# A change to a kernel

A Trainium2 kernel in Tile. Each change is traced through the code before it is run; then its result is given, and at the end why.

## The inputs

From the reference program:

~~~python
D_MODEL = 1024
BATCH = 1
SEQ = 128
DEPTH = 2
DEC_BATCH = 1
DEC_SEQ = 128
PAST_LEN = 128
GRID_W = 64
N_BRANCH = 4
BRANCH_W = D_MODEL // N_BRANCH
CHUNK = 64
Q_BLOCK = 128
D_FF = 2816
N_MOD = 9
RMS_EPS = 1e-6
A_N = 64
A_HEADS = BRANCH_W // A_N
A_W = A_HEADS * A_N
A_LORA_W = 64
A_LORA_A = 64
A_LORA_G = 160
A_GN_EPS = 64e-5
A_SIZES = (A_W, A_W, A_W, A_LORA_W, A_LORA_W, A_LORA_A, A_LORA_A, A_LORA_G)
A_COLS = 3 * A_W + 2 * A_LORA_W + 2 * A_LORA_A + A_LORA_G
B_HEADS = 4
B_DK = BRANCH_W // (2 * B_HEADS)
B_DV = BRANCH_W // B_HEADS
B_LORA = 16
GLA_TAU = 16.0
B_QK = B_HEADS * B_DK
B_V = B_HEADS * B_DV
B_SIZES = (B_QK, B_QK, B_V, B_LORA, B_LORA, B_V)
B_COLS = 2 * B_QK + 2 * B_V + 2 * B_LORA
C_HEADS = 4
C_DK = BRANCH_W // C_HEADS
C_DV = BRANCH_W // C_HEADS
CONV_W = 3
C_QKV = C_HEADS * (2 * C_DK + C_DV)
C_V = C_HEADS * C_DV
C_SIZES = (C_QKV, C_V, C_HEADS, C_HEADS, C_HEADS, C_HEADS)
C_COLS = C_QKV + C_V + 4 * C_HEADS
D_HD = 64
~~~

The reference program's inputs, by name, type and shape:

~~~text
x_prompt: float32 [1, 128, 1024]
x_sample: float32 [1, 128, 1024]
c: float32 [1, 1024]
cache_attn_k: float32 [1, 2, 128, 2, 64]
cache_attn_v: float32 [1, 2, 128, 2, 64]
state_rwkv: float32 [1, 2, 2, 4, 64, 64]
state_gla: float32 [1, 2, 2, 4, 32, 64]
state_delta: float32 [1, 2, 2, 4, 64, 64]
c_ctx: float32 [1024]
norm_g: float32 [2, 3, 1024]
w_mod: float32 [2, 1024, 9216]
b_mod: float32 [2, 9216]
ffn_w_in: float32 [2, 2, 1024, 5632]
ffn_w_out: float32 [2, 2, 2816, 1024]
w_in: float32 [2, 1024, 7632]
rwkv_mu: float32 [2, 1184]
rwkv_w0: float32 [2, 2, 256]
rwkv_w_up: float32 [2, 2, 64, 256]
rwkv_a0: float32 [2, 2, 256]
rwkv_a_up: float32 [2, 2, 64, 256]
rwkv_g_up: float32 [2, 160, 256]
rwkv_k_k: float32 [2, 256]
rwkv_k_a: float32 [2, 256]
rwkv_r_k: float32 [2, 4, 64]
rwkv_ln_g: float32 [2, 256]
rwkv_ln_b: float32 [2, 256]
gla_alpha_up: float32 [2, 2, 16, 128]
gla_alpha_b: float32 [2, 2, 128]
gla_norm_g: float32 [2, 64]
delta_conv: float32 [2, 3, 768]
delta_a_log: float32 [2, 2, 4]
delta_dt_bias: float32 [2, 2, 4]
delta_norm_g: float32 [2, 64]
attn_q_norm: float32 [2, 64]
attn_k_norm: float32 [2, 64]
w_branch: float32 [2, 4, 256, 1024]
w_out: float32 [2, 1024, 1024]
final_norm_g: float32 [1024]
~~~

## The kernel

This version passes the check below. Parts that the changes do not touch are left out, as marked.

~~~python
from contextlib import ExitStack
import math
import ml_dtypes
import numpy as np
import concourse.bass as bass
from concourse import mybir
F32 = mybir.dt.float32
F32R = mybir.dt.float32r
BF16 = mybir.dt.bfloat16
AF = mybir.ActivationFunctionType
ALU = mybir.AluOpType
AX = mybir.AxisListType
PSUM = bass.MemoryType.PSUM
DRAM = bass.MemoryType.DRAM
DEPTH = 2
# ... lines 16 to 19 left out
RAW_BUFS, HI_BUFS = 3, 4
# ... lines 21 to 23 left out
def constants():
# ... lines 25 to 34 left out
    wg = []
    for d in range(2):
        cols = []
        for l in LVLS:
            blk = (t // (2 * l)) * (2 * l)
            up = (t % (2 * l)) >= l
# ... lines 41 to 47 left out
        wg.append(np.concatenate([suf] + cols + [inc], 1))
    si = np.arange(128)[:, None] % 32
    ti = np.arange(32)[None, :]
    ms = [2.0 * f(si == ti)]
    t16 = np.arange(16)[None, :]
    for d in range(2):
        for l in (16, 8, 4, 2, 1):
            tt = (t16 // l) * 2 * l + t16 % l + (l if d == 0 else 0)
            su = (si % (2 * l)) >= l
            ms.append(f((si // (2 * l) == tt // (2 * l)) & (su if d else ~su)))
    parts["gmask"] = np.concatenate(ms, 1)
    parts["hsel"] = f(s // 32 == np.arange(4)[None, :])
    ch = np.arange(128) % 64
    ax, half, fr = ch // 32, (ch // 16) % 2, ch % 16
    tok = np.arange(128)
    pos = np.where(ax[:, None] == 0, tok[None, :] // 64, tok[None, :] % 64).astype(np.float32)
    inv = (1.0 / (np.float32(10000.0) ** (np.arange(0, 32, 2, dtype=np.float32) / np.float32(32)))).astype(np.float32)
    ang = (pos * inv[fr][:, None]).astype(np.float32)
    parts["cos"] = f(np.cos(ang))
    parts["sin"] = f(np.sin(ang)) * np.where(half == 0, -1.0, 1.0).astype(np.float32)[:, None]
    parts["perm"] = f((s ^ 16) == t)
    off, o = {}, 0
    for k, v in parts.items():
        off[k] = (o, v.shape[1])
        o += v.shape[1]
    return (np.ascontiguousarray(np.concatenate(list(parts.values()), 1)), off,
            np.concatenate(wg, 1).astype(ml_dtypes.bfloat16))
CONSTS, COFF, CONSTB = constants()
class Net:
    def __init__(self, ctx, tc, ia, oa, dbg=None):
        self.tc, self.nc, self.ia, self.oa, self.dbg = tc, tc.nc, ia, oa, dbg or {}
        nc = self.nc
        E = ctx.enter_context
        self.cp = E(tc.tile_pool(name="cp", bufs=1))
        self.raw = E(tc.tile_pool(name="raw", bufs=RAW_BUFS))
        self.hl = E(tc.tile_pool(name="hl", bufs=HI_BUFS))
        self.hp = E(tc.tile_pool(name="hp", bufs=1))
        self.sm = E(tc.tile_pool(name="sm", bufs=2))
        self.ps = E(tc.tile_pool(name="ps", bufs=2, space=PSUM))
        self.pw = E(tc.tile_pool(name="pw", bufs=3, space=PSUM))
# ... lines 88 to 97 stand in the diff
        self.zb = self.cp.tile([1, 512], BF16, name="zb")
        nc.gpsimd.memset(self.zb, 0.0)
        self.cols = {}
    def col(self, v):
        if v not in self.cols:
            t = self.cp.tile([128, 1], F32, name=f"col{len(self.cols)}")
# ... lines 104 to 108 left out
    def wkt(self, name="wk"):
        return self.pw.tile([128, 512], F32, tag="wk", name=name)
    def act(self, out, in_, func, bias=0.0, scale=1.0, accum=None):
        kw = {} if accum is None else {"accum_out": accum}
        if isinstance(bias, float) and bias != 0.0:
            p0 = out.base_partition() if hasattr(out, "base_partition") else 0
            bias = self.col(bias)[p0:p0 + out.shape[0]]
        self.nc.scalar.activation(out, in_, func, bias=bias, scale=scale, **kw)
# ... lines 117 to 127 left out
    def tr(self, out, in_):
        p0 = in_.base_partition()
        n = in_.shape[0]
        self.nc.tensor.transpose(out, in_, self.ident[p0:p0 + n, p0:p0 + n])
    def split(self, hi, lo, src):
        self.act(hi, src, AF.Copy)
# ... lines 134 to 137 left out
    def wload(self, srcs, nk, nc_):
        raw = self.raw.tile([128, 1088], F32, tag="raw", name="raw")
        rv = raw[:, :nk * nc_].rearrange("p (k c) -> p k c", k=nk)
        for o, v in srcs:
            self.nc.sync.dma_start(out=rv[:, :, o:o + v.shape[2]], in_=v)
        def part(k0, n):
# ... lines 144 to 146 left out
            self.split(hi[:, :w], lo[:, :w], raw[:, k0 * nc_:k0 * nc_ + w])
            return [p[:, :w].rearrange("p (k c) -> p k c", k=n) for p in (hi, lo)]
        return part
    def gemm(self, out2, wview, nkc, xhi, xlo, step=4, ncol=256, segs=None):
        k0 = 0
        nm = (ncol + 127) // 128
        while k0 < nkc:
# ... lines 154 to 159 left out
            for kk in range(0, nk, 2):
                n2 = min(2, nk - kk)
                wh, wl = part(kk, n2)
                for m in range(nm):
                    o = out2[:, m * 256:(m + 1) * 256]
                    sl = slice(m * 128, (m + 1) * 128)
                    for k in range(n2):
                        kc = k0 + kk + k
                        self.mm(o, wh[:, k, sl], xhi[:, kc, :], start=(kc == 0 and m == 0), stop=False)
                        self.mm(o, wh[:, k, sl], xlo[:, kc, :], start=False, stop=False)
# ... lines 170 to 211 stand in the diff
            self.ts(d[:, 20:24], P[:, 10:14], 0.5, None, ALU.mult)
            self.ts(d[:, 24:26], P[:, 16:18], 0.5, None, ALU.mult)
# ... lines 214 to 230 stand in the diff
        nc.gpsimd.memset(self.cT, 0.0)
        self.act(self.cT[:, :, 0:2], self.G[:, 0:16].rearrange("p (s k) -> p k s", s=2), AF.Silu)
        self.mod = [self.cp.tile([128, 72, 2], F32, name=f"mod{l}") for l in range(DEPTH)]
    def mod_part(self, pool, l, q):
        nc = self.nc
        w = self.ia["w_mod"][l].rearrange("(k p) c -> p k c", p=128)
        na = 2 if q < 4 else 1
        acc = self.py.tile([128, 512], F32, tag="y", name="acc")
        for k in range(8):
            for a in range(na):
                raw = pool.tile([128, 1024], F32, tag="mraw", name="mraw", bufs=6)
                c0 = q * 2048 + a * 1024
                nc.sync.dma_start(out=raw[:, :1024], in_=w[:, k, c0:c0 + 1024])
                for j in range(4):
                    self.mm(acc[32 * j:32 * j + 32, 256 * a:256 * a + 256], self.cT[:, k, :],
                            raw[:, 256 * j:256 * j + 256], k == 0 and a == 0, k == 7 and a == na - 1)
                yield
        row = pool.tile([128, 512], F32, tag="mrow", name="modrow", bufs=2)
        nc.vector.tensor_copy(row[:, :256 * na], acc[:, :256 * na])
        p = self.py.tile([128, 512], F32, tag="y", name="acct")
        for c in range(2 * na):
            self.tr(p[:, c * 128:(c + 1) * 128], row[:, c * 128:(c + 1) * 128])
        for a in range(na):
            v = p[:, 256 * a:256 * a + 256].rearrange("p (c j e) -> p j c e", c=2, j=4)[:, :, :, 0:2]
            k0 = 16 * q + 8 * a
            b = self.bm[l][:, k0:k0 + 8].rearrange("p (j c) -> p j c", j=4).unsqueeze(3)
# ... lines 257 to 259 left out
    def fill(self, n):
        tc = self.tc
        tc.cur_priority += PRIO
        for _ in range(n):
# ... lines 264 to 266 left out
    def modcols(self, l, i):
        P, _ = self.P[l]
# ... lines 269 to 292 left out
    def adaln(self, l, i):
# ... lines 294 to 296 left out
        with self.tc.tile_pool(name="ad", bufs=1) as ap:
# ... lines 298 to 305 left out
    def ffn(self, l, w, i, parts):
# ... lines 307 to 312 left out
        with self.tc.tile_pool(name="zp", bufs=1) as zp:
# ... lines 314 to 339 left out
    def brow(self, pool, ap1, n, name, off=0, tile=None):
        if tile is None:
            tile = pool.tile([128, n], F32, name=name)
            off = 0
        self.nc.sync.dma_start(out=tile[:, off:off + n], in_=ap1.partition_broadcast(128))
        return tile
# ... lines 346 to 354 left out
    def t(self, tag, shape, dtype=F32, name=None, bufs=None):
        return self.mx.tile(shape, dtype, tag=tag, name=name or tag, bufs=bufs)
    def mixing(self, l):
# ... lines 358 to 360 left out
        with self.tc.tile_pool(name="mx", bufs=1) as mx:
# ... lines 362 to 381 left out
    def brow(self, tile, off, n, ap1):
        self.nc.sync.dma_start(out=tile[:, off:off + n], in_=ap1.partition_broadcast(128))
# ... lines 384 to 399 left out
    def proj_a(self, l):
        P, d = self.P[l]
# ... lines 402 to 416 left out
    def proj_c(self, l):
        P, _ = self.P[l]
# ... lines 419 to 443 left out
    def proj_t(self, l):
# ... lines 445 to 447 left out
        self.VD = self.t("VD", [128, 2, 128])
        self.SC = self.t("SC", [128, 2, 16])
        pt = [self.mmt("pT"), self.mmt("pT")]
        for k0 in range(0, 8, 2):
            part = self.wload([(0, w[:, k0:k0 + 2, B0 + 256:B0 + 512]), (256, w[:, k0:k0 + 2, D0 + 384:D0 + 512]),
                               (384, w[:, k0:k0 + 2, C0 + 1024:C0 + 1040])], 2, 400)
            for k in range(2):
                kc = k0 + k
                wh, wl = part(k, 1)
                for s in range(2):
                    o = pt[s][:, :400]
                    xh, xl = hhi[:, kc, s * 128:(s + 1) * 128], hlo[:, kc, s * 128:(s + 1) * 128]
                    self.mm(o, xh, wh[:, 0], start=(kc == 0), stop=False)
                    self.mm(o, xl, wh[:, 0], start=False, stop=False)
                    self.mm(o, xh, wl[:, 0], start=False, stop=(kc == 7))
        for s in range(2):
            self.act(self.VB[:, s], pt[s][:, 0:256], AF.Copy)
            nc.vector.tensor_copy(self.VD[:, s], pt[s][:, 256:384])
            nc.vector.tensor_copy(self.SC[:, s], pt[s][:, 384:400])
    def proj_b(self, l):
# ... lines 468 to 472 left out
        self.act(self.QB[:, 0], pv[:, 0], AF.Copy, scale=32 ** -0.5)
        self.act(self.QB[:, 1], pv[:, 1], AF.Copy)
        self.SRB = self.proj_gate(B0 + 544, "SRB")
    def proj_d(self, l):
        w, (hhi, hlo) = self.win, self.h
        self.QD = self.t("QD", [128, 2, 3, 128])
# ... lines 479 to 481 left out
        for s in range(2):
            self.act(self.QD[:, s, 0:2], pv[:, s], AF.Copy)
        p = self.mmt("pD")
        self.gemm(p, w[:, :, D0 + 256:D0 + 384], 8, hhi, hlo, ncol=128)
        self.act(self.QD[:, :, 2], p[:, :256].rearrange("p (s t) -> p s t", s=2), AF.Copy)
    def rwkv_front(self, l):
        nc, ia, C = self.nc, self.ia, self.C
        P, dv = self.P[l]
        PA = self.PA
        r, k, v = PA[:, 0:2], PA[:, 2:4], PA[:, 4:6]
# ... lines 492 to 513 stand in the diff
        for d in range(2):
            p = self.wkt()
            for s in range(2):
                self.mm(p[:, 256 * s:256 * s + 256], th[64 * d:64 * d + 64, s], wup[64 * d:64 * d + 64], True, True)
            self.tt(sg[:, :, 256 * d:256 * d + 256], p.rearrange("p (s c) -> p s c", s=2),
                    w0[:, 256 * d:256 * d + 256].unsqueeze(1).to_broadcast([128, 2, 256]), ALU.add)
# ... lines 520 to 522 left out
        for d in range(2):
            p = self.wkt()
            for c in range(2):
                self.mm(p[:, 256 * c:256 * c + 256], aup[64 * d:64 * d + 64, 128 * c:128 * c + 128],
# ... lines 527 to 533 left out
        for c in range(2):
            self.ts(krv[:, c], k[:, c], P[:, 14 + c:15 + c], None, ALU.mult)
# ... lines 536 to 542 left out
        self.VA = VA = self.t("VA", [128, 2, 256])
        p = self.wkt()
        for s in range(2):
            for c in range(2):
# ... lines 547 to 557 stand in the diff
        self.ts(sgd[0:32, 1], sgd[0:32, 1], 0.5, 0.5, ALU.mult, ALU.add)
        p = self.wkt()
        for c in range(2):
            o = p[:, 256 * c:256 * c + 256]
            self.mm(o, gup[:, 0, 128 * c:128 * c + 128], sgd[:, 0], True, False)
            self.mm(o, gup[0:32, 1, 128 * c:128 * c + 128], sgd[0:32, 1], False, True)
        self.gA = self.t("gA", [128, 512])
        self.act(self.gA, p, AF.Copy)
        self.SA = SA = self.t("S", [128, 4, 2, 4, 128], name="SA")
# ... lines 567 to 572 left out
        for d in range(2):
            wr = C["wr_f"] if d == 0 else C["wr_b"]
            masks = C["lt_le"] if d == 0 else C["gt_ge"]
            strict = masks[:, 0:128].unsqueeze(1).to_broadcast([128, 2, 128])
            incl = masks[:, 128:256].unsqueeze(1).to_broadcast([128, 2, 128])
# ... lines 578 to 580 left out
            em = self.t("em", [128, 2, 1], bufs=2)
            el = self.t("el", [128, 2, 1], bufs=2)
# ... lines 583 to 605 left out
            S0s = self.t("S0s", [128, 2, 128])
            self.tt(S0s, S0T[:, 2 * d:2 * d + 2], em.to_broadcast([128, 2, 128]), ALU.mult)
            for s in range(2):
                sd = 2 * s + d
                def prod(j, e):
                    p = self.wkt()
                    rows = slice(64 * e, 64 * e + 64)
# ... lines 613 to 658 left out
    def gather(self, S, sd, d):
# ... lines 660 to 662 left out
        for b in range(4):
            rows = slice(32 * b, 32 * b + 32)
# ... lines 665 to 670 left out
    def inverse(self, S):
        nc = self.nc
        d2 = self.dr.tile([4, 16, 32, 32], F32, tag="d2", name="d2")
        L = self.t("a4", [64, 32, 32], name="Lb")
        nc.sync.dma_start(out=L, in_=self.d1.rearrange("b y s t -> (b y) s t"))
        T = self.t("b4", [64, 32, 32], name="Tb")
        nc.gpsimd.memset(T, 0.0)
        nc.gpsimd.memset(T.rearrange("p a b -> p (a b)")[:, 0:1024:33], 1.0)
        for j in range(31):
# ... lines 680 to 682 left out
            a = L[:, j, j + 1:32].unsqueeze(1).to_broadcast([64, n, m])
            b = T[:, 0:n, j:j + 1].to_broadcast([64, n, m])
            self.tt(tv, a, b, ALU.mult)
            self.tt(T[:, 0:n, j + 1:32], T[:, 0:n, j + 1:32], tv, ALU.subtract)
        nc.sync.dma_start(out=d2.rearrange("b y s t -> (b y) s t"), in_=T)
        TA = self.t("TA", [128, 16, 32])
        for b in range(4):
            nc.sync.dma_start(out=TA[32 * b:32 * b + 32], in_=d2[b].rearrange("y s t -> s y t"))
        TB = self.t("GB", [128, 2, 4, 32], name="TB")
# ... lines 692 to 694 left out
    def solve(self, S, U, sd, d):
        flat = lambda r: U[r, sd].rearrange("p h v -> p (h v)")
        for n in range(4):
            i = n if d == 0 else 3 - n
            rows = slice(32 * i, 32 * i + 32)
            if d == 0 and n:
                p = self.wkt("sv")
                for h in range(4):
                    self.mm(p[rows, 64 * h:64 * h + 64], S[0:32 * i, sd, 0, h, 32 * i:32 * i + 32], U[0:32 * i, sd, h],
                            True, True)
                self.tt(flat(rows), flat(rows), p[rows, 0:256], ALU.subtract)
            p = self.wkt("sv")
            for h in range(4):
                T = self.TA[rows, 4 * sd + h] if d == 0 else self.TB[rows, sd // 2, h]
                self.mm(p[rows, 64 * h:64 * h + 64], T, U[rows, sd, h], True, True)
            self.act(flat(rows), p[rows, 0:256], AF.Copy)
            if d == 1 and i:
                left = slice(0, 32 * i)
                p = self.wkt("sv")
                for h in range(4):
# ... lines 715 to 725 stand in the diff
        UA, SA = self.UA, self.SA
        for s in range(2):
            for d in range(2):
                sd = 2 * s + d
# ... lines 730 to 732 left out
                if s == 0:
                    p = self.wkt()
                    for c in range(2):
                        o = p[:, 128 * c:128 * c + 128]
# ... lines 737 to 743 stand in the diff
        p = self.wkt()
        self.mm(p, C["bo"], y, True, True)
        self.stt(y, p, -1.0 / 64, y, ALU.mult, ALU.add)
        rs = self.t("rsn", [128, 512])
# ... lines 748 to 751 left out
        for c in range(2):
            self.ts(o[:, c], yv[:, c], P[:, 38 + c:39 + c], P[:, 40 + c:41 + c], ALU.mult, ALU.add)
# ... lines 754 to 756 left out
    def ymix(self, m, y):
        self.dump("y" + "ABCD"[m], y)
        hi = self.t("yhi", [128, 2, 256], F32R, bufs=2)
        lo = self.t("ylo", [128, 2, 256], F32R, bufs=2)
        self.split(hi, lo, y.rearrange("p c s t -> p c (s t)"))
        self.Y = getattr(self, "Y", {})
        self.Y[m] = (hi, lo)
    def delta_front(self, l):
        nc, ia, C = self.nc, self.ia, self.C
# ... lines 766 to 781 stand in the diff
        VC = big[:, 2048:2560].rearrange("p (s c) -> p s c", s=2)
        rs = self.t("c4", [128, 1024], name="rsC")
        self.headnorm(QC[:, 0:2].rearrange("p c s t -> p (c s t)"), rs[:, 0:512], 512, 1.0, 1e-6, post=math.log(0.125))
        self.headnorm(QC[:, 2:4].rearrange("p c s t -> p (c s t)"), rs[:, 512:1024], 512, 1.0, 1e-6)
# ... lines 786 to 790 left out
        for s in range(2):
            for c in range(2):
                o = s * 256 + c * 128
                self.tr(p[:, o:o + 128], QC[:, 4 + c, s])
        nc.vector.tensor_copy(VC, p.rearrange("p (s c) -> p s c", s=2))
        self.KT = self.t("S0s", [128, 256], name="KT")
        p = self.wkt()
        for c in range(2):
            self.tr(p[:, 128 * c:128 * c + 128], KQ[:, 0, c, 0])
# ... lines 800 to 804 left out
        self.act(ea, ab[:, 0:8], AF.Exp)
        gx = self.t("gx", [128, 2, 8])
        gl = self.t("gl", [128, 2, 8])
        self.tt(gx, self.SC[:, :, 8:16], ab[:, 8:16].unsqueeze(1).to_broadcast([128, 2, 8]), ALU.add)
# ... lines 809 to 812 left out
        self.stt(gl, gl, -1.0, ea.unsqueeze(1).to_broadcast([128, 2, 8]), ALU.mult, ALU.mult)
        self.wfin = w = self.t("wfin", [128, 8])
        p = self.wkt()
        self.mm(p[:, 0:4], C["gt_ge"][:, 0:128], gl[:, 0, 0:4], True, True)
        self.mm(p[:, 4:8], C["lt_le"][:, 0:128], gl[:, 0, 4:8], True, True)
# ... lines 818 to 838 left out
        for s in range(2):
            DM = []
            for d in range(2):
# ... lines 842 to 848 left out
                bm = self.t("w2", [128, 4, 128], name="bm")
                self.tt(bm, inc, be[:, s, 4 * d:4 * d + 4].unsqueeze(2).to_broadcast([128, 4, 128]), ALU.mult)
                self.tt(dm, dm, bm, ALU.mult)
                DM.append(dm)
            eh = lambda ap, e: ap.rearrange("p (c e) t -> p c e t", e=2)[:, :, e]
            for e in range(2):
                rows = slice(64 * e, 64 * e + 64)
                pg = self.wkt("pg")
                for c in range(2):
                    self.mm(pg[:, 256 * c:256 * c + 256], KQ[rows, s, c, 0], KQ[rows, s, c].rearrange("p j t -> p (j t)"),
# ... lines 859 to 865 left out
            for d in range(2):
# ... lines 867 to 869 left out
                else:
                    p = self.wkt()
                    for c in range(2):
                        self.mm(p[:, 128 * c:128 * c + 128], EK[:, d, c, 0], S0[:, d, c], True, True)
                        self.mm(self.yC[:, 256 + 128 * c:384 + 128 * c], S0[:, d, c], EK[:, d, c, 1], False, False)
                    self.tt(U, VC[:, s], p[:, 0:256], ALU.subtract)
    def delta_back(self, l):
        P, dv = self.P[l]
        UD, SD = self.UD, self.SD
        for s in range(2):
            for d in range(2):
# ... lines 881 to 884 left out
                if s == 0:
                    wu = self.t("kd", [128, 4, 64], name="wu")
                    self.tt(wu, UD[:, sd], self.wfin[:, 4 * d:4 * d + 4].unsqueeze(2).to_broadcast([128, 4, 64]), ALU.mult)
                    p = self.wkt()
# ... lines 889 to 895 stand in the diff
        rs = self.t("rsn", [128, 512])
        self.headnorm(yp, rs, 512, 1.0 / 64, 1e-6)
        y = self.t("yo", [128, 2, 2, 128])
        yv = yp.rearrange("p (s c t) -> p c s t", s=2, c=2)
        rv = rs.rearrange("p (s c t) -> p c s t", s=2, c=2)
        for c in range(2):
            self.stt(y[:, c], yv[:, c], gcol, rv[:, c], ALU.mult, ALU.mult)
        self.tt(y, y, sr.rearrange("p (c s t) -> p c s t", c=2, s=2), ALU.mult)
        self.ymix(m, y)
    def gla(self, l):
# ... lines 906 to 924 stand in the diff
        for s in range(2):
            self.mm(p[:, 256 * s:256 * s + 256], self.PA[32:64, 9, s], up[32:64], True, True)
        self.tt(la.rearrange("p (s c) -> p s c", s=2), p.rearrange("p (s c) -> p s c", s=2),
                ab.unsqueeze(1).to_broadcast([128, 2, 256]), ALU.add)
# ... lines 929 to 933 left out
        for i, tag in enumerate(("w1a", "w1b", "w1c")):
            b = self.t(tag, [128, 512], BF16, name=f"la{i}")
            self.act(b, la, AF.Copy)
            if i < 2:
                self.tt(la, la, b, ALU.subtract)
            lp.append(b)
        yB = self.py.tile([128, 512], F32, tag="y", name="yB")
        self.mm(yB, self.zb[:, 0:128], self.zb, True, False)
        gmask = C["gmask"]
        for s in range(2):
            qx = self.t("kd", [128, 4, 128], name="qx")
            for h in range(4):
                self.act(qx[:, h], q[:, s], AF.Identity, scale=C["hsel"][:, h:h + 1])
            AT = self.t("kka", [128, 4, 128], name="AT")
            Dg = self.t("Dg", [128, 4, 32])
            zqq = self.t("S0T", [128, 2, 4, 64], name="zqq")
# ... lines 950 to 953 left out
            self.tt(Dg, p[:, 0:128].rearrange("p (h t) -> p h t", h=4),
                    gmask[:, 0:32].unsqueeze(1).to_broadcast([128, 4, 32]), ALU.mult)
            Zs = []
            o = 1 if s == 0 else 0
            for d in range(2):
                c0 = 1152 * d + (0 if s == 0 else 128)
                Z = self.t("cd"[d] + "4", [128, 8, 128], name="Z")
# ... lines 961 to 972 left out
                for i, lv in enumerate(LVLS):
# ... lines 974 to 976 left out
                    kv = half(Z[:, o + i])[:, su]
# ... lines 978 to 982 left out
                    if lv == 64:
# ... lines 984 to 986 left out
                        self.act(AT[s0:s0 + 64, :, t0:t0 + 64], p[s0:s0 + 64, 0:256].rearrange("p (h t) -> p h t", h=4),
                                 AF.Copy)
# ... lines 989 to 995 left out
                    else:
# ... lines 997 to 1002 left out
                        self.tt(X, pc[:, 64 * g:64 * g + 64].rearrange("p (h t) -> p h t", h=4),
                                gmask[:, m0:m0 + 16].unsqueeze(1).to_broadcast([128, 4, 16]), ALU.mult)
# ... lines 1005 to 1007 left out
            for b in range(4):
                r = slice(32 * b, 32 * b + 32)
                self.act(AT[r, :, 32 * b:32 * b + 32], Dg[r], AF.Copy)
            for h in range(4):
                self.mm(self.yhead(yB, s, h), self.VB[:, s, 64 * h:64 * h + 64], AT[:, h], False, False)
            for d in range(2):
                if s == 1:
                    for c in range(2):
                        self.mm(yB[:, 256 + 128 * c:384 + 128 * c], S0[:, d, c], Zs[d][:, 7], False, False)
                else:
                    p = self.wkt()
                    self.tr(p[:, 0:128], Zs[d][:, 0])
                    kt = self.t("ktB", [128, 128])
                    nc.vector.tensor_copy(kt, p[:, 0:128])
                    p = self.wkt()
# ... lines 1023 to 1031 stand in the diff
        nc, ia, C = self.nc, self.ia, self.C
        P, dv = self.P[l]
        QD = self.QD
        rs = self.t("c4", [128, 768], name="rsD")
        qf = QD.rearrange("p s c t -> p (s c t)")
        self.headnorm(qf, rs, 768, 1.0 / 64, 1e-6)
# ... lines 1038 to 1057 stand in the diff
        bc = lambda nm: C[nm].unsqueeze(1).to_broadcast([128, 3, 128])
        self.tt(rot, p[:, 0:384].rearrange("p (c t) -> p c t", c=3), bc("sin"), ALU.mult)
        self.tt(QD[:, 1], QD[:, 1], bc("cos"), ALU.mult)
        self.tt(QD[:, 1, 0:2], QD[:, 1, 0:2], rot[:, 0:2], ALU.add)
        self.tt(KK[:, 128:256], QD[:, 1, 2], rot[:, 2], ALU.add)
        yD = self.t("S0T", [128, 2, 2, 128], name="yoD")
        for s in range(2):
            nk = 1 + s
            Pm = self.t("e4", [128, 4, 256], name="Pm")
            st = self.t("pst", [128, 3, 4], bufs=2)
            for n in range(2):
                p = self.wkt()
                rows = slice(64 * n, 64 * n + 64)
                kt = QD[rows, 0, 2] if s == 0 else KK[rows]
                for g in range(2):
                    self.mm(p[:, 256 * g:256 * g + 128 * nk], QD[rows, s, g], kt, True, True)
                pv = p.rearrange("p (g t) -> p g t", g=2)[:, :, :128 * nk]
                nc.vector.tensor_reduce(st[:, 0, 2 * n:2 * n + 2], pv, AX.X, ALU.max)
                self.ts(st[:, 1, 2 * n:2 * n + 2], st[:, 0, 2 * n:2 * n + 2], -0.125, None, ALU.mult)
                for g in range(2):
                    h = 2 * n + g
                    self.act(Pm[:, h, :128 * nk], pv[:, g], AF.Exp, scale=0.125, bias=st[:, 1, h:h + 1],
                             accum=st[:, 2, h:h + 1])
            nc.vector.reciprocal(st[:, 0], st[:, 2])
            self.tt(Pm[:, :, :128 * nk], Pm[:, :, :128 * nk], st[:, 0].unsqueeze(2).to_broadcast([128, 4, 128 * nk]),
                    ALU.mult)
            PT = []
            for kb in range(nk):
                p = self.wkt()
                for h in range(4):
                    self.tr(p[:, 128 * h:128 * h + 128], Pm[:, h, 128 * kb:128 * kb + 128])
                pt = self.t("m1", [128, 4, 128], name="PT", bufs=2)
                self.act(pt, p.rearrange("p (h t) -> p h t", h=4), AF.Copy)
                PT.append(pt)
            vs = [self.VD[:, 0]] if s == 0 else [cv, self.VD[:, 1]]
# ... lines 1093 to 1102 left out
    def branch(self, l, m, first=False):
        w, (hhi, hlo) = self.win, self.h
        yhi, ylo = self.Y[m]
        wb = self.ia["w_branch"][l, m].rearrange("(k p) c -> p k c", p=128)
        for j in range(4):
            th = self.t("th", [128, 2, 256], bufs=2)
# ... lines 1109 to 1121 left out
    def merge_out(self, l):
        ghi = self.t("big10", [128, 8, 256], F32R, name="ghi")
        glo = self.t("S", [128, 8, 256], F32R, name="glo")
# ... lines 1125 to 1127 left out
        wo = self.ia["w_out"][l].rearrange("(k p) c -> p k c", p=128)
# ... lines 1129 to 1131 left out
            self.residual(p, j, ga)
    def finish(self):
        nc = self.nc
        ctx = ExitStack()
# ... lines 1136 to 1185 stand in the diff
~~~

## The check

Each version is built for the chip and then run in the instruction-level simulator with its race detector on. The run must end, and the outputs must be finite and agree with the reference within bounds. A version can fail by a data race, a semaphore race, a deadlock, NaN or inf, wrong values, a read of memory that it has not written, or a refusal by the build. The simulator fills memory that was never written with NaN and refuses most reads of bytes that still belong to an earlier tile. Tile gives a tile its slot at its first write; tiles of one tag take their slots in the order in which the code first writes them, while other ready work may be reordered; a deadlock over slots is found when the kernel is built.

## Change 1, to the kernel above

~~~diff
--- before.py
+++ after.py
@@ -88,10 +88,9 @@
         self.py = E(tc.tile_pool(name="py", bufs=3, space=PSUM))
         self.dr = E(tc.tile_pool(name="dr", bufs=2, space=DRAM))
         cst = self.cp.tile([128, CONSTS.shape[1]], F32, name="cst")
-        nc.sync.dma_start(out=cst, in_=ia["consts"])
+        self.cst = cst
         self.C = {k: cst[:, o:o + n] for k, (o, n) in COFF.items()}
         self.wg = self.cp.tile([128, CONSTB.shape[1]], BF16, name="wg")
-        nc.sync.dma_start(out=self.wg, in_=ia["constb"])
         self.ident = self.C["ident"]
         self.ones = self.cp.tile([128, 128], F32, name="ones")
         nc.gpsimd.memset(self.ones, 1.0)
@@ -170,42 +169,19 @@
                         self.mm(o, wl[:, k, sl], xhi[:, kc, :], start=False,
                                 stop=(kc == nkc - 1 and m == nm - 1))
             k0 += nk
-    def load_rows(self, items, name):
-        nc = self.nc
-        r = self.raw.tile([128, 1088], F32, tag="raw", name="rows")[:, 0:128]
-        nc.gpsimd.memset(r, 0.0)
-        for row, c, v in items:
-            nc.sync.dma_start(out=r[row:row + v.shape[0], c:c + v.shape[1]], in_=v)
-        p = self.wkt()
-        self.tr(p[:, :128], r)
-        o = self.cp.tile([128, 128], F32, name=name)
-        nc.vector.tensor_copy(o, p[:, :128])
-        return o
     def params_g(self):
-        ia = self.ia
-        r2 = lambda ap: ap.rearrange("(n w) -> n w", w=128)
-        self.P, self.bm = [], []
-        self.G = self.load_rows([(0, 0, r2(ia["c_ctx"])), (8, 0, ia["c"].rearrange("o (n w) -> (o n) w", w=128)),
-                                 (16, 0, r2(ia["final_norm_g"]))], "prm_g")
-        self.bm = [self.load_rows([(0, 0, r2(ia["b_mod"][l]))], f"bm{l}") for l in range(DEPTH)]
+        self.G = self.cp.tile([128, 24 + 72 * DEPTH], F32, name="prm_g")
+        self.nc.sync.dma_start(out=self.G, in_=self.ia["pk_g"])
+        self.nc.sync.dma_start(out=self.ident, in_=self.ia["consts"][:, 0:128])
+        self.bm = [self.G[:, 24 + 72 * l:96 + 72 * l] for l in range(DEPTH)]
+    def consts(self):
+        self.nc.sync.dma_start(out=self.cst[:, 128:], in_=self.ia["consts"][:, 128:])
+        self.nc.sync.dma_start(out=self.wg, in_=self.ia["constb"])
     def params(self):
-        ia = self.ia
-        r2 = lambda ap: ap.rearrange("(n w) -> n w", w=128)
-        one = lambda ap: ap.unsqueeze(0)
         self.P = []
         for l in range(DEPTH):
-            it = [(0, 0, ia["rwkv_mu"][l, 0:1152].rearrange("(n w) -> n w", w=128)),
-                  (9, 0, one(ia["rwkv_mu"][l, 1152:1184])),
-                  (10, 0, ia["rwkv_a0"][l].rearrange("d (n w) -> (d n) w", w=128)),
-                  (14, 0, r2(ia["rwkv_k_k"][l])), (16, 0, r2(ia["rwkv_k_a"][l])),
-                  (18, 0, ia["rwkv_r_k"][l].rearrange("(n a) w -> n (a w)", a=2)),
-                  (20, 0, ia["delta_conv"][l].rearrange("d (n w) -> (d n) w", w=128)),
-                  (38, 0, r2(ia["rwkv_ln_g"][l])), (40, 0, r2(ia["rwkv_ln_b"][l])),
-                  (46, 0, ia["norm_g"][l].rearrange("d (n w) -> (d n) w", w=128))]
-            for i, nm in enumerate(("gla_norm_g", "delta_norm_g", "attn_q_norm", "attn_k_norm")):
-                for j in range(2):
-                    it.append((42 + i, 64 * j, one(ia[nm][l])))
-            P = self.load_rows(it, f"prm{l}")
+            P = self.cp.tile([128, PRM], F32, name=f"prm{l}")
+            self.nc.sync.dma_start(out=P, in_=self.ia["pk_p"][l])
             d = self.cp.tile([128, 32], F32, name=f"drv{l}")
             self.ts(d[:, 0:10], P[:, 0:10], -1.0, 1.0, ALU.mult, ALU.add)
             self.ts(d[:, 10:20], P[:, 0:10], 0.5, None, ALU.mult)
@@ -214,17 +190,9 @@
             self.ts(d[:, 26:28], P[:, 42:44], 0.5, None, ALU.mult)
             self.P.append((P, d))
     def load_x(self):
-        nc = self.nc
         self.xT = self.cp.tile([128, 8, 256], F32, name="xT")
-        for s, nm in enumerate(("x_prompt", "x_sample")):
-            for h in range(2):
-                xt = self.raw.tile([128, 1088], F32, tag="raw", name="raw")
-                nc.scalar.dma_start(out=xt[:, :512], in_=self.ia[nm][0, :, h * 512:(h + 1) * 512])
-                p = self.wkt()
-                for k in range(4):
-                    self.tr(p[:, k * 128:(k + 1) * 128], xt[:, k * 128:(k + 1) * 128])
-                nc.vector.tensor_copy(self.xT[:, 4 * h:4 * h + 4, s * 128:(s + 1) * 128],
-                                      p.rearrange("p (k t) -> p k t", k=4))
+        for h in range(2):
+            self.nc.scalar.dma_start(out=self.xT[:, 4 * h:4 * h + 4], in_=self.ia["pk_x"][:, 4 * h:4 * h + 4])
     def cond(self):
         nc = self.nc
         self.cT = self.cp.tile([128, 8, 32], F32, name="cT")
@@ -492,22 +460,16 @@
         flat = lambda ap: ap.rearrange("p s t -> p (s t)")
         wup = self.t("w1a", [128, 256], name="wup")
         aup = self.t("w1b", [128, 256], name="aup")
-        nc.sync.dma_start(out=wup, in_=ia["rwkv_w_up"][l].rearrange("d j c -> (d j) c"))
-        nc.sync.dma_start(out=aup, in_=ia["rwkv_a_up"][l].rearrange("d j c -> (d j) c"))
         gs = self.t("e4", [128, 4, 256], name="gs")
         gup, sgd = gs[:, 0:2], gs[:, 2:4]
-        nc.sync.dma_start(out=gup[:, 0], in_=ia["rwkv_g_up"][l, 0:128])
-        nc.sync.dma_start(out=gup[0:32, 1], in_=ia["rwkv_g_up"][l, 128:160])
         w0 = self.t("w2", [128, 512], name="w0")
-        for d in range(2):
-            self.brow(w0, 256 * d, 256, ia["rwkv_w0"][l, d])
-        S0 = self.t("S0", [128, 4, 128], name="S0A")
-        nc.gpsimd.memset(S0, 0.0)
-        for d in range(2):
-            for h in range(4):
-                e = h % 2
-                nc.sync.dma_start(out=S0[64 * e:64 * e + 64, 2 * d + h // 2, 64 * e:64 * e + 64],
-                                  in_=ia["state_rwkv"][0, l, d, h])
+        S0T = self.t("S0T", [128, 4, 128])
+        pk = ia["pk_a"][l]
+        nc.sync.dma_start(out=wup, in_=pk[:, 0:256])
+        nc.sync.dma_start(out=aup, in_=pk[:, 256:512])
+        nc.sync.dma_start(out=w0, in_=pk[:, 512:1024])
+        nc.sync.dma_start(out=gup, in_=pk[:, 1024:1536].rearrange("p (a c) -> p a c", a=2))
+        nc.sync.dma_start(out=S0T, in_=pk[:, 1536:2048].rearrange("p (j t) -> p j t", j=4))
         th = self.t("w1c", [128, 2, 128], name="thw")
         self.act(th, PA[:, 6], AF.Tanh)
         sg = self.t("a4", [128, 2, 512], name="sg")
@@ -547,11 +509,6 @@
                 o = s * 256 + c * 128
                 self.tr(p[:, o:o + 128], v[:, c, s])
         nc.vector.tensor_copy(VA, p.rearrange("p (s c) -> p s c", s=2))
-        p = self.wkt()
-        for j in range(4):
-            self.tr(p[:, 128 * j:128 * j + 128], S0[:, j])
-        S0T = self.t("S0T", [128, 4, 128])
-        nc.vector.tensor_copy(S0T, p.rearrange("p (j t) -> p j t", j=4))
         self.act(sgd[:, 0], flat(PA[:, 8]), AF.Tanh, scale=0.5)
         self.act(sgd[0:32, 1], flat(PA[0:32, 9]), AF.Tanh, scale=0.5)
         self.ts(sgd[:, 0], sgd[:, 0], 0.5, 0.5, ALU.mult, ALU.add)
@@ -715,11 +672,9 @@
                     self.mm(p[left, 64 * h:64 * h + 64], S[rows, sd, 0, h, left], U[rows, sd, h], True, True)
                 self.tt(flat(left), flat(left), p[left, 0:256], ALU.subtract)
     def state_out(self, p, dst):
-        sf = self.t("sfin", [128, 2, 128], bufs=1)
-        self.nc.vector.tensor_copy(sf, p[:, 0:256].rearrange("p (c k) -> p c k", c=2))
-        for h in range(4):
-            e = h % 2
-            self.nc.sync.dma_start(out=dst[h], in_=sf[64 * e:64 * e + 64, h // 2, 64 * e:64 * e + 64])
+        sf = self.t("sfin", [128, 256], bufs=1)
+        self.act(sf, p[:, 0:256], AF.Copy)
+        self.nc.sync.dma_start(out=dst, in_=sf)
     def rwkv_back(self, l):
         C = self.C
         P, dv = self.P[l]
@@ -737,7 +692,7 @@
                         self.mm(o, UA[:, sd, 2 * c:2 * c + 2].rearrange("p h v -> p (h v)"), self.fin[d][:, c, 0],
                                 True, False)
                         self.mm(o, self.VA[:, 0, 128 * c:128 * c + 128], self.fin[d][:, c, 1], False, True)
-                    self.state_out(p, self.oa["new_state_rwkv"][0, l, d])
+                    self.state_out(p, self.oa["o_rwkv"][l, d])
         self.mm(self.yA, self.zb[:, 0:128], self.zb, False, True)
         y = self.t("m1", [128, 512], name="ysA", bufs=2)
         self.act(y, self.yA, AF.Copy)
@@ -766,16 +721,8 @@
         P, dv = self.P[l]
         QC = self.QC
         S0 = self.t("S0", [128, 2, 2, 128], name="S0C")
-        nc.gpsimd.memset(S0, 0.0)
-        for d in range(2):
-            for h in range(4):
-                e = h % 2
-                nc.sync.dma_start(out=S0[64 * e:64 * e + 64, d, h // 2, 64 * e:64 * e + 64],
-                                  in_=ia["state_delta"][0, l, d, h])
-        ab = self.t("ab", [128, 16])
-        for d in range(2):
-            self.brow(ab, 4 * d, 4, ia["delta_a_log"][l, d])
-            self.brow(ab, 8 + 4 * d, 4, ia["delta_dt_bias"][l, d])
+        nc.sync.dma_start(out=S0, in_=ia["pk_c"][l].rearrange("p (d c v) -> p d c v", d=2, c=2))
+        ab = P[:, 70:86]
         big = self.t("big10", [128, 2560], name="delta")
         KQ = big[:, 0:1024].rearrange("p (s c j t) -> p s c j t", s=2, c=2, j=2)
         EK = big[:, 1024:2048].rearrange("p (d c j t) -> p d c j t", d=2, c=2, j=2)
@@ -889,7 +836,7 @@
                     for c in range(2):
                         self.mm(p[:, 128 * c:128 * c + 128], self.KT[:, 128 * c:128 * c + 128],
                                 wu[:, 2 * c:2 * c + 2].rearrange("p h v -> p (h v)"), True, True)
-                    self.state_out(p, self.oa["new_state_delta"][0, l, d])
+                    self.state_out(p, self.oa["o_delta"][l, d])
         self.mm(self.yC, self.zb[:, 0:128], self.zb, False, True)
         self.headout(self.yC, 2, dv[:, 27:28], self.SRC)
     def headout(self, yp, m, gcol, sr):
@@ -906,19 +853,13 @@
         nc, ia, C = self.nc, self.ia, self.C
         P, dv = self.P[l]
         q, k = self.QB[:, 0], self.QB[:, 1]
-        up = self.t("S0s", [64, 256], name="upB")
-        nc.gpsimd.memset(up[32:64], 0.0)
-        nc.sync.dma_start(out=up[32:48, 0:128], in_=ia["gla_alpha_up"][l, 0])
-        nc.sync.dma_start(out=up[48:64, 128:256], in_=ia["gla_alpha_up"][l, 1])
+        up = self.t("S0s", [128, 256], name="upB")
         ab = self.t("kd", [128, 256], name="abB")
-        for d in range(2):
-            self.brow(ab, 128 * d, 128, ia["gla_alpha_b"][l, d])
         S0 = self.t("S0", [128, 2, 2, 128], name="S0B")
-        nc.gpsimd.memset(S0, 0.0)
-        for d in range(2):
-            for h in range(4):
-                nc.sync.dma_start(out=S0[32 * h:32 * h + 32, d, h // 2, 64 * (h % 2):64 * (h % 2) + 64],
-                                  in_=ia["state_gla"][0, l, d, h])
+        pk = ia["pk_b"][l]
+        nc.sync.dma_start(out=up, in_=pk[:, 0:256])
+        nc.sync.dma_start(out=ab, in_=pk[:, 256:512])
+        nc.sync.dma_start(out=S0, in_=pk[:, 512:1024].rearrange("p (d c v) -> p d c v", d=2, c=2))
         la = self.t("w2", [128, 512], name="laB")
         lb = self.t("En", [128, 512], name="lbB")
         p = self.wkt()
@@ -1023,9 +964,7 @@
                     self.mm(p[:, 0:256], kt, self.VB[:, 0], True, True)
                     sf = self.t("sfin", [128, 256], name="sfB")
                     nc.vector.tensor_copy(sf, p[:, 0:256])
-                    for h in range(4):
-                        nc.sync.dma_start(out=self.oa["new_state_gla"][0, l, d, h],
-                                          in_=sf[32 * h:32 * h + 32, 64 * h:64 * h + 64])
+                    nc.sync.dma_start(out=self.oa["o_gla"][l, d], in_=sf)
         self.mm(yB, self.zb[:, 0:128], self.zb, False, True)
         self.headout(yB, 1, dv[:, 26:27], self.SRB)
     def attention(self, l):
@@ -1038,20 +977,12 @@
         rv = rs.rearrange("p (s c t) -> p s c t", s=2, c=3)
         self.stt(QD[:, :, 0:2], QD[:, :, 0:2], P[:, 44:45], rv[:, :, 0:2], ALU.mult, ALU.mult)
         self.stt(QD[:, :, 2], QD[:, :, 2], P[:, 45:46], rv[:, :, 2], ALU.mult, ALU.mult)
-        p = self.wkt()
-        self.tr(p[:, 0:128], QD[:, 0, 2])
-        kc = self.t("ktB", [128, 128], name="kcO")
-        nc.vector.tensor_copy(kc, p[:, 0:128])
-        nc.sync.dma_start(out=self.oa["new_cache_attn_k"][0, l].rearrange("t h d -> t (h d)"), in_=kc)
-        nc.sync.dma_start(out=self.oa["new_cache_attn_v"][0, l].rearrange("t h d -> t (h d)"), in_=self.VD[:, 0])
-        ck = self.t("S0s", [128, 128], name="ckD")
+        nc.sync.dma_start(out=self.oa["o_k"][l], in_=QD[:, 0, 2])
+        nc.sync.dma_start(out=self.oa["o_v"][l], in_=self.VD[:, 0])
         cv = self.t("cvD", [128, 128])
-        nc.sync.dma_start(out=ck, in_=ia["cache_attn_k"][0, l].rearrange("t h d -> t (h d)"))
-        nc.sync.dma_start(out=cv, in_=ia["cache_attn_v"][0, l].rearrange("t h d -> t (h d)"))
         KK = self.t("w1a", [128, 256], name="KK")
-        p = self.wkt()
-        self.tr(p[:, 0:128], ck)
-        nc.vector.tensor_copy(KK[:, 0:128], p[:, 0:128])
+        nc.sync.dma_start(out=KK[:, 0:128], in_=ia["pk_d"][l, :, 0:128])
+        nc.sync.dma_start(out=cv, in_=ia["pk_d"][l, :, 128:256])
         p = self.wkt()
         self.mm(p[:, 0:384], C["perm"], QD[:, 1].rearrange("p c t -> p (c t)"), True, True)
         rot = self.t("En", [128, 3, 128], name="rotD")
@@ -1136,50 +1067,99 @@
         r = self.rstd(ctx.enter_context(self.tc.tile_pool(name="fin", bufs=1)))
         for k in range(8):
             self.stt(self.xT[:, k], self.xT[:, k], self.G[:, 16 + k:17 + k], r, ALU.mult, ALU.mult)
-        for s, nm in enumerate(("y_prompt", "y_sample")):
-            for h in range(2):
-                p = self.wkt()
-                for k in range(4):
-                    self.tr(p[:, 128 * k:128 * k + 128], self.xT[:, 4 * h + k, 128 * s:128 * s + 128])
-                o = self.raw.tile([128, 1088], F32, tag="raw", name="raw")
-                self.act(o[:, :512], p, AF.Copy)
-                nc.sync.dma_start(out=self.oa[nm][0, :, 512 * h:512 * h + 512], in_=o[:, :512])
+            self.nc.sync.dma_start(out=self.oa["o_y"][:, k], in_=self.xT[:, k])
         ctx.close()
 def build(tc, ia, oa):
     with ExitStack() as ctx:
         net = Net(ctx, tc, ia, oa)
         net.params_g()
+        net.load_x()
         net.cond()
         with tc.tile_pool(name="m0", bufs=1) as pool:
             for _ in net.mod_part(pool, 0, 0):
                 pass
-        net.load_x()
+        net.consts()
         net.params()
         for l in range(DEPTH):
             net.ffn(l, 0, 0, [(l, 1), (l, 2), (l, 3)])
             net.mixing(l)
             net.ffn(l, 1, 2, [(l, 4)] + ([(l + 1, 0)] if l + 1 < DEPTH else []))
         net.finish()
-INS = ["x_prompt", "x_sample", "c", "cache_attn_k", "cache_attn_v", "state_rwkv", "state_gla", "state_delta", "c_ctx",
-       "norm_g", "w_mod", "b_mod", "ffn_w_in", "ffn_w_out", "w_in", "rwkv_mu", "rwkv_w0", "rwkv_w_up", "rwkv_a0",
-       "rwkv_a_up", "rwkv_g_up", "rwkv_k_k", "rwkv_k_a", "rwkv_r_k", "rwkv_ln_g", "rwkv_ln_b", "gla_alpha_up",
-       "gla_alpha_b", "gla_norm_g", "delta_conv", "delta_a_log", "delta_dt_bias", "delta_norm_g", "attn_q_norm",
-       "attn_k_norm", "w_branch", "w_out", "final_norm_g"]
-OUTS = [("y_prompt", (1, 128, 1024)), ("y_sample", (1, 128, 1024)),
-        ("new_cache_attn_k", (1, DEPTH, 128, 2, 64)), ("new_cache_attn_v", (1, DEPTH, 128, 2, 64)),
-        ("new_state_rwkv", (1, DEPTH, 2, 4, 64, 64)), ("new_state_gla", (1, DEPTH, 2, 4, 32, 64)),
-        ("new_state_delta", (1, DEPTH, 2, 4, 64, 64))]
+PRM = 86
+WEIGHTS = ["w_mod", "ffn_w_in", "ffn_w_out", "w_in", "w_branch", "w_out"]
+OUTS = [("o_y", (128, 8, 256)), ("o_k", (DEPTH, 128, 128)), ("o_v", (DEPTH, 128, 128)),
+        ("o_rwkv", (DEPTH, 2, 128, 256)), ("o_gla", (DEPTH, 2, 128, 256)), ("o_delta", (DEPTH, 2, 128, 256))]
+def pack(i):
+    f = lambda a: np.asarray(a)
+    rows = lambda a: f(a).reshape(-1, 128)
+    L = range(DEPTH)
+    o = {n: f(i[n]) for n in WEIGHTS}
+    o["consts"], o["constb"] = CONSTS, CONSTB
+    x = np.stack([f(i["x_prompt"])[0], f(i["x_sample"])[0]])
+    o["pk_x"] = x.reshape(2, 128, 8, 128).transpose(3, 2, 0, 1).reshape(128, 8, 256)
+    o["pk_g"] = np.concatenate([rows(i["c_ctx"]), rows(i["c"]), rows(i["final_norm_g"]), rows(i["b_mod"])]).T
+    P, A, B, C, D_ = [], [], [], [], []
+    spread = lambda v: np.broadcast_to(f(v).reshape(1, -1), (128, f(v).size))
+    for l in L:
+        g = lambda n: f(i[n])[l]
+        mu = np.zeros((10, 128), np.float32)
+        mu.reshape(-1)[:1184] = g("rwkv_mu")
+        two = lambda n: np.concatenate([g(n), g(n)]).reshape(1, 128)
+        r = [mu, rows(g("rwkv_a0")), rows(g("rwkv_k_k")), rows(g("rwkv_k_a")), rows(g("rwkv_r_k")),
+             rows(g("delta_conv")), rows(g("rwkv_ln_g")), rows(g("rwkv_ln_b")), two("gla_norm_g"), two("delta_norm_g"),
+             two("attn_q_norm"), two("attn_k_norm"), rows(g("norm_g"))]
+        P.append(np.concatenate([np.concatenate(r).T, spread(g("delta_a_log")), spread(g("delta_dt_bias"))], 1))
+        gup = np.zeros((128, 2, 256), np.float32)
+        gup[:, 0], gup[:32, 1] = g("rwkv_g_up")[:128], g("rwkv_g_up")[128:]
+        st = f(i["state_rwkv"])[0, l]
+        S = np.zeros((128, 2, 2, 128), np.float32)
+        for d in range(2):
+            for h in range(4):
+                e = 64 * (h % 2)
+                S[e:e + 64, d, h // 2, e:e + 64] = st[d, h].T
+        A.append(np.concatenate([g("rwkv_w_up").reshape(128, 256), g("rwkv_a_up").reshape(128, 256), spread(g("rwkv_w0")),
+                                 gup.reshape(128, 512), S.reshape(128, 512)], 1))
+        up = np.zeros((128, 256), np.float32)
+        up[32:48, :128], up[48:64, 128:] = g("gla_alpha_up")
+        st = f(i["state_gla"])[0, l]
+        S = np.zeros((128, 2, 2, 128), np.float32)
+        for d in range(2):
+            for h in range(4):
+                e = 64 * (h % 2)
+                S[32 * h:32 * h + 32, d, h // 2, e:e + 64] = st[d, h]
+        B.append(np.concatenate([up, spread(g("gla_alpha_b")), S.reshape(128, 512)], 1))
+        st = f(i["state_delta"])[0, l]
+        S = np.zeros((128, 2, 2, 128), np.float32)
+        for d in range(2):
+            for h in range(4):
+                e = 64 * (h % 2)
+                S[e:e + 64, d, h // 2, e:e + 64] = st[d, h]
+        C.append(S.reshape(128, 512))
+        D_.append(np.concatenate([f(i["cache_attn_k"])[0, l].reshape(128, 128).T,
+                                  f(i["cache_attn_v"])[0, l].reshape(128, 128)], 1))
+    for n, v in zip("pabcd", (P, A, B, C, D_)):
+        o["pk_" + n] = np.stack(v)
+    return {"in_" + k: np.ascontiguousarray(v) for k, v in o.items()}
+def unpack(o):
+    y = o["o_y"].reshape(128, 8, 2, 128).transpose(2, 3, 1, 0).reshape(2, 1, 128, 1024)
+    heads = lambda a, n: np.stack([a.reshape(DEPTH, 2, 4, n, 4, 64)[:, :, h, :, h] for h in range(4)], 2)[None]
+    def pairs(a):
+        a = a.reshape(DEPTH, 2, 2, 64, 2, 2, 64)
+        return np.stack([a[:, :, h % 2, :, h // 2, h % 2] for h in range(4)], 2)[None]
+    kv = lambda a: a.reshape(1, DEPTH, 128, 2, 64)
+    r = (y[0], y[1], kv(o["o_k"].transpose(0, 2, 1)), kv(o["o_v"]), pairs(o["o_rwkv"]), heads(o["o_gla"], 32),
+         pairs(o["o_delta"]))
+    return tuple(np.ascontiguousarray(v) for v in r)
 def kernel(**inputs):
     import concourse.bacc as _bacc
     import concourse.tile as _tile
     from concourse.bass_utils import run_bass_kernel_spmd as _run
     nc = _bacc.Bacc("TRN2", target_bir_lowering=False, num_devices=1)
-    arrays = {f"in_{n}": np.ascontiguousarray(inputs[n]) for n in INS}
-    arrays["in_consts"], arrays["in_constb"] = CONSTS, CONSTB
+    arrays = pack(inputs)
     ia = {k[3:]: nc.dram_tensor(k, a.shape, mybir.dt.from_np(a.dtype), kind="ExternalInput").ap()
           for k, a in arrays.items()}
     oa = {n: nc.dram_tensor("out_" + n, s, F32, kind="ExternalOutput").ap() for n, s in OUTS}
-    with _tile.TileContext(nc) as tc:
+    with _tile.TileContext(nc, pool_alloc_mode="queue") as tc:
         build(tc, ia, oa)
     r = _run(nc, [arrays], core_ids=[0])
-    return tuple(r.results[0]["out_" + n] for n, _ in OUTS)
+    return unpack({n: r.results[0]["out_" + n] for n, _ in OUTS})
~~~

### Trace

1. Hunks in order.
- `__init__`: the loads of `cst` and `wg` are removed.
- `params_g`, `consts`, `params`: `load_rows` goes. `G` [128,168] comes from `pk_g`, `ident` from `consts[:, 0:128]`, `P` [128,86] from `pk_p`.
- `load_x`: two ScalarE-queue DMAs from `pk_x` into `xT`.
- `rwkv_front`: five DMAs from `pk_a`. `S0T` is allocated early, and the `S0A` tile and its transposes go.
- `state_out`: an ACT copy into `sfin` [128,256], then one DMA.
- `rwkv_back`, `delta_back`: new output names.
- `delta_front`: `S0` from `pk_c`, `ab = P[:, 70:86]`.
- `gla`: `up` is now [128,256] in tag `S0s`, with three DMAs from `pk_b` and one output DMA.
- `attention`: `o_k` direct from `QD`, `KK` and `cv` from `pk_d`.
- `finish`: `xT[:, k]` is stored directly.
- `build`: new order. Also `pack`, `unpack`, and `pool_alloc_mode="queue"`.

2. Are the constants written before their first read? `ident` is written by `dma_start(out=self.ident, in_=consts[:, 0:128])` in `params_g`. The first printed read is `self.tr(p..., row...)` in `mod_part`, which comes later. This is right only if "ident" has offset 0. The first entries of `parts` are left out. A nonzero offset would load wrong columns and leave 0:128 unwritten. `cst[:, 128:]` and `wg` are written in `net.consts()` before `params`, `ffn` and `mixing`. `cond` and the printed `mod_part` lines read `G`, `cT`, `ident` and `bm` only; lines 257 to 259 are left out.

3. `G` layout. `pk_g` rows are c_ctx 8, c 8, final_norm_g 8, and b_mod 2×9216/128 = 144. The total is 168 = 24 + 72·2. `G[:, 0:16]` and `G[:, 16+k]` keep their meaning. `bm[0] = G[:, 24:96]` and `bm[1] = G[:, 96:168]`. `mod_part` reads `k0:k0+8` with k0 = 0 at q=0 and k0 = 64 at q=4, a=0, ending at 72. `pk_g` is made contiguous, so each partition is one 672-byte run.

4. `P` layout against the old row numbers. mu 0–9, a0 10–13, k_k 14–15, k_a 16–17, r_k 18–19, conv 3·768/128 = 18 rows at 20–37, ln_g 38–39, ln_b 40–41, four doubled norms 42–45, norm_g 24 rows at 46–69. All match the old offsets. a_log fills 70–77 and dt_bias 78–85, so the width is 86 = `PRM`. The old `ab` held a_log at 4d and dt_bias at 8+4d, which is the order of `spread` over (d,h). `self.act(ea, ab[:, 0:8], AF.Exp)` and `ab[:, 8:16]` are fp32 SBUF slices starting at bytes 280 and 312, aligned. The old tile had zeros beyond column 70, and no printed line reads them.

5. `xT`. The old content was `xT[p,k,s·128+t] = x_s[t,k·128+p]`. In `pack`, (s,t,k,p) transposed by (3,2,0,1) gives (p,k,s,t), the same. In `unpack`, (p,k,s,t) by (2,3,1,0) gives (s,t,k,p), reshaped to 1024 = k·128+p. `finish` stores each `xT[:, k]` after its `stt`, a dependence on the same tile. The eight destinations `o_y[:, k]` are disjoint.

6. `pk_a`. Columns are wup 0:256, aup 256:512, w0 512:1024, gup 1024:1536, S 1536:2048, and the DMAs slice exactly these. The old `S0[64e+a, 2d+h//2, 64e+b] = st[a,b]` was transposed per j into `S0T[64e+b, j, 64e+a]`. The new block is `st[d,h].T` at index (d, h//2), which flattens to j = 2d + h//2. Off-diagonal zeros come from `np.zeros`. `gup[32:128, 1]` is now written with zeros, and `sgd = gs[:, 2:4]` is a disjoint range.

7. Can the earlier `S0T` cause a slot deadlock? Tag `S0T` has one slot, shared with `zqq` in `gla` and `yoD` in `attention`. Its first write moves from the middle of `rwkv_front` to the top. No printed line in between takes tag `S0T`, so the order of first writes within the tag is unchanged. `mixing` opens the `mx` pool anew, so in layer 1 the DMA must wait for the users of released pools on its bytes. These are operations of an earlier-traced function or layer, and none needs a later sync-queue DMA in the printed code. The order of calls in `mixing` is left out. Dropping `S0A` from tag `S0` and `ckD` from tag `S0s` removes waits; it adds none.

8. `state_out`. `self.act(sf, p[:, 0:256], AF.Copy)` reads PSUM on ScalarE, a legal operand. Are all 256 columns written? In `rwkv_back`, `o = p[:, 128c:128c+128]` for c = 0, 1 has a 128-column stationary operand, so all 128 partitions are written. In `delta_back` `KT[:, 128c:…]` does likewise. The old copy read the same range. The off-diagonal blocks now reach DRAM, finite, and are dropped by `pairs`. That function views (l,d,e,64,c,e',64) and picks e = h%2, c = h//2, e' = h%2, which equals `sf[64e:, h//2, 64e:]`. The advanced picks are integers, so the result is (l,d,64,64), stacked at axis 2.

9. `gla`. `up[32:64]` is read by the matmul, and `pk_b` rows 32:48 and 48:64 hold the two directions with zeros elsewhere. Tag `S0s` is already 1 KiB per partition from `[128,2,128]`, so nothing grows. The layout of `S0` matches the old DMA index. `heads(a, 32)` reshapes 128×256 to (4,32,4,64) and takes [h,:,h], equal to `sf[32h:, 64h:]`. `sfB` is fully written by the copy from `p[:, 0:256]`.

10. `attention`: is the DMA read of `QD[:, 0, 2]` safe against later writes? It follows `stt(QD[:, :, 2], ...)`. The later in-place `tt` lines write `QD[:, 1]` only. In layer 1 the `mx` pool is opened anew, and a pool on the bytes of the released one waits for all of its users. The data is [channel, token], and `o_k.transpose(0,2,1)` restores [token, channel]. `KK[:, 0:128]` gets cache-k transposed on the host, and `KK[:, 128:256]` is still written by `tt`. Tag `w1a` is shared by `wup`, `KK` and `la0`, in unchanged order.

11. Build. All new DMAs are fp32 to fp32 or bf16 to bf16 with contiguous last dims, so there is no cast on HWDGE. SBUF use shrinks: `G` takes 672 B against 3×512, and `P` 344 B against 512. `pool_alloc_mode="queue"` changes how the scoped pools `m0`, `ad`, `zp`, `mx` and `fin` are placed. The Trainium skill does not say what this mode does, and the pool totals cannot be formed from the printed lines. A placement that fails to fit is possible but is not shown. `xT` and `cT` are created before `m0`; the `P` tiles are created after it.

12. Weighing. No printed line produces a fault, and every host layout matches the old device layout. The riskiest new access is the split load of `cst`, closed by `dma_start(out=self.ident, ...)` before `mod_part` and `net.consts()` before `ffn`, given offset 0. The remaining risk is a build refusal under the queue allocation mode, then an unwritten read of a constant. The forecast is a pass.

Verdict before the run: it passes the check (chance of passing: 66 in 100).

### Result

The version passed the check.

## Why change 1 passed

A near version read memory that it had not written, or went out of bounds:

~~~text
RuntimeError: Attempt to read data for sbuf tensor cst_81 (id: 6) accessed memory that's uninitialized
~~~

From that version to this one:

~~~diff
--- before.py
+++ after.py
@@ -173,7 +173,8 @@
         self.G = self.cp.tile([128, 24 + 72 * DEPTH], F32, name="prm_g")
         self.nc.sync.dma_start(out=self.G, in_=self.ia["pk_g"])
+        self.nc.sync.dma_start(out=self.ident, in_=self.ia["consts"][:, 0:128])
         self.bm = [self.G[:, 24 + 72 * l:96 + 72 * l] for l in range(DEPTH)]
     def consts(self):
-        self.nc.sync.dma_start(out=self.cst, in_=self.ia["consts"])
+        self.nc.sync.dma_start(out=self.cst[:, 128:], in_=self.ia["consts"][:, 128:])
         self.nc.sync.dma_start(out=self.wg, in_=self.ia["constb"])
     def params(self):
~~~

The change removes the load of `cst` from `__init__` and moves its columns from 128 on into `consts()`, which `build` calls only after `net.mod_part(pool, 0, 0)`. That first `mod_part` already reads a constant: `self.tr(p[:, c * 128:(c + 1) * 128], row[...])` passes `self.ident`, a slice of `cst`, to the transpose, four times since `na` is 2 at q = 0.

The rule comes from the code's order and the simulator's check: bytes whose reads that check judges, as here the identity's, must have a writer traced before their first reader. The line that satisfies it is `dma_start(out=self.ident, in_=self.ia["consts"][:, 0:128])` in `params_g`, which runs before `cond` and `mod_part`. The later load is narrowed to `self.cst[:, 128:]`, so the two DMAs together cover the tile once.

The near version lacked the early DMA and loaded all of `cst` in `consts()`. Its message reports an uninitialized read of `cst_81`. It names the tensor but not the instruction; the reader is likely the first transpose in `mod_part`. The kernel before the change was protected by `dma_start(out=cst, in_=ia["consts"])` in `__init__`. On a chip the near version's transposes would likely use stale SBUF bytes as the identity (not run).

The trace in hindsight. Step 2 decided it, tying the `ident` DMA in `params_g` to the transpose in `mod_part`; step 12 ranked that access the riskiest, and the near version failed on `cst`.

Steps 2 and 12 rested on offset 0 for "ident", whose entry in `parts` is left out; the pass settles it. Step 7 rested on the left-out call order in `mixing`; the build found no slot deadlock. Step 11 left `pool_alloc_mode="queue"` open; the build accepted it. The counts of steps 3 and 4 recount correctly: 168 columns, 672 bytes, width 86, byte 280.

To carry over. When the load of a shared constants tile is moved later in the build order, list every reader traced before the new position, including helpers such as `tr` that use a slice implicitly, and find the write that covers each slice.
